# A change to a kernel

A Trainium2 kernel in raw Bass for eight cores. Each change is traced through the code before it is run; then its result is given, and at the end why.

## The inputs

From the reference program:

~~~python
D_MODEL = 1024
BATCH = 16
SEQ = 256
DEPTH = 4
DEC_BATCH = 4
DEC_SEQ = 1024
PAST_LEN = 256
GRID_W = 64
N_MIXERS = 2
N_DIFF_LAYERS = (DEPTH + 1) // 2
N_NA_LAYERS = DEPTH // 2
DIFF_DK = 64
DIFF_DV = 2 * DIFF_DK
DIFF_HEADS = D_MODEL // (2 * DIFF_DK)
NA_DH = 64
NA_HEADS = D_MODEL // NA_DH
NA_KH_MAX = 8
NA_KW = 16
NA_QB_W = 16
NA_KB_W = NA_QB_W + NA_KW
D_FF = 4 * D_MODEL
ROPE_BASE = 10000.0
EPS = 1e-6
NEG_INF = -1e30
def setup_inputs(seed: int = 0) -> dict:
    key = jax.random.key(seed)
    ks = jax.random.split(key, 40)
    def nrm(k, shape, scale=1.0):
        return jax.random.normal(k, shape, jnp.float32) * scale
    D = D_MODEL
    return {
        "x_prompt": nrm(ks[0], (BATCH, SEQ, D)),
        "x_sample": nrm(ks[1], (DEC_BATCH, DEC_SEQ, D)),
        "cache_diff_k": nrm(ks[2], (DEC_BATCH, N_DIFF_LAYERS, PAST_LEN, DIFF_HEADS, 2 * DIFF_DK)),
        "cache_diff_v": nrm(ks[3], (DEC_BATCH, N_DIFF_LAYERS, PAST_LEN, DIFF_HEADS, DIFF_DV)),
        "cache_na_k": nrm(ks[4], (DEC_BATCH, N_NA_LAYERS, PAST_LEN, NA_HEADS, NA_DH)),
        "cache_na_v": nrm(ks[5], (DEC_BATCH, N_NA_LAYERS, PAST_LEN, NA_HEADS, NA_DH)),
        "c": nrm(ks[6], (DEC_BATCH, D)),
        "c_ctx": nrm(ks[7], (D,)),
        "w_ada": nrm(ks[8], (DEPTH, D, 6 * D), 0.5 * D ** -0.5),
        "b_ada": nrm(ks[9], (DEPTH, 6 * D), 0.01),
        "norm_mix_g": 1.0 + nrm(ks[10], (DEPTH, D), 0.02),
        "norm_mlp_g": 1.0 + nrm(ks[11], (DEPTH, D), 0.02),
        "w_fc1": nrm(ks[12], (DEPTH, D, D_FF), D ** -0.5),
        "w_fc2": nrm(ks[13], (DEPTH, D_FF, D), D_FF ** -0.5),
        "w_qkv_diff": nrm(ks[14], (N_DIFF_LAYERS, D, 3 * D), D ** -0.5),
        "w_o_diff": nrm(ks[15], (N_DIFF_LAYERS, DIFF_HEADS * DIFF_DV, D), (DIFF_HEADS * DIFF_DV) ** -0.5),
        "q_norm_diff_g": 1.0 + nrm(ks[16], (N_DIFF_LAYERS, DIFF_DK), 0.02),
        "k_norm_diff_g": 1.0 + nrm(ks[17], (N_DIFF_LAYERS, DIFF_DK), 0.02),
        "lambda_q1": nrm(ks[18], (N_DIFF_LAYERS, DIFF_DK), 0.1),
        "lambda_k1": nrm(ks[19], (N_DIFF_LAYERS, DIFF_DK), 0.1),
        "lambda_q2": nrm(ks[20], (N_DIFF_LAYERS, DIFF_DK), 0.1),
        "lambda_k2": nrm(ks[21], (N_DIFF_LAYERS, DIFF_DK), 0.1),
        "subln_g": 1.0 + nrm(ks[22], (N_DIFF_LAYERS, DIFF_DV), 0.02),
        "w_qkv_na": nrm(ks[23], (N_NA_LAYERS, D, 3 * D), D ** -0.5),
        "w_o_na": nrm(ks[24], (N_NA_LAYERS, NA_HEADS * NA_DH, D), (NA_HEADS * NA_DH) ** -0.5),
        "q_norm_na_g": 1.0 + nrm(ks[25], (N_NA_LAYERS, NA_DH), 0.02),
        "k_norm_na_g": 1.0 + nrm(ks[26], (N_NA_LAYERS, NA_DH), 0.02),
        "rel_bias_na": nrm(ks[27], (N_NA_LAYERS, NA_HEADS, 2 * NA_KH_MAX - 1, 2 * NA_KW - 1), 0.1),
    }
~~~

## The kernel

This version passes the check below. Parts that the changes do not touch are left out, as marked.

~~~python
import math
from contextlib import ExitStack
import numpy as np
import concourse.bass as bass
import concourse.mybir as mybir
from concourse.bass_utils import run_bass_kernel_spmd
F32 = mybir.dt.float32
BF16 = mybir.dt.bfloat16
AF = mybir.ActivationFunctionType
ALU = mybir.AluOpType
AX = mybir.AxisListType
D = 1024
NT = 1024
DEPTH = 4
L_CTX = 256
EPS = 1e-6
MASKED = -30000.0
N_CORES = 8
NS = 4
def is_na(l):
    return l % 2 == 1
def spread(groups, extra):
    out = []
    for i, g in enumerate(groups):
        out += g + extra.get(i, [])
    return out
def late_norm(l, w, start):
    got = {start: [("nsq", l, w, 7, 1), ("nrs", l, w, 1)]}
    for i in range(4):
        got[start + 1 + i] = [("nap", l, w, 2 * i, 1), ("nap", l, w, 2 * i + 1, 1)]
    return got
def proj_order(l):
    groups, back = [], []
    for j in range(4):
        for hf in range(2):
            for i in range(2):
                for X in range(2):
                    g = (l, X, 2 * j + i, hf)
                    items = [("qk",) + g]
                    back.append(g)
                    if len(back) >= 2:
                        items.append(("qn",) + back[-2])
                        if is_na(l):
                            items.append(("qf",) + back[-2])
                        elif len(back) >= 3:
                            items.append(("qf",) + back[-3])
                    groups.append(items)
                groups.append([("v", l, j // 2, hf * 4 + (j % 2) * 2 + i)])
    tail = [("qn",) + back[-1]]
    tail += [("qf",) + back[-1]] if is_na(l) else [("qf",) + back[-2], ("qf",) + back[-1]]
    extra = late_norm(l, 0, 0) if l > 0 else {0: [("nrs", l, 0, 1)], **{
        1 + i: [("nap", l, 0, 2 * i, 1), ("nap", l, 0, 2 * i + 1, 1)] for i in range(4)}}
    if l == 0:
        for i in range(4):
            extra[12 + 8 * i] = extra.get(12 + 8 * i, []) + [("ada", 0, 4 + i)]
    if is_na(l):
        tail.append(("vex", l))
    return [("ones", l)] + spread(groups, extra) + tail
def diff_order(l):
    ada = [("ada", 0, s) for s in range(8, 12)] + [("ada", 1, s) for s in range(12)] if l == 0 else \
        [("ada", l + 1, s) for s in range(12)]
    tiles = [(u, kb) for u in range(16) for kb in range(10)]
    out = [("ds", l) + tiles[0], ("ds", l) + tiles[1]]
    for n, (u, kb) in enumerate(tiles):
        out.append(("dv", l, u, kb))
        if n + 2 < len(tiles):
            out.append(("ds", l) + tiles[n + 2])
        if kb == 1 and u < len(ada):
            out.append(ada[u])
        if u > 0 and kb in (1, 3, 6):
            out.append(("de", l, u - 1, {1: 1, 3: 2, 6: 3}[kb]))
        if kb == 9:
            out.append(("de", l, u, 0))
    return out, [[("de", l, 15, 1)], [("de", l, 15, 2)], [("de", l, 15, 3)]]
# ... lines 75 to 82 left out
    for n, it in enumerate(stream):
# ... lines 84 to 93 left out
    groups = [[("o", l, m, hf)] for hf in range(2) for m in range(8)]
    extra = {}
    for i, items in enumerate(late):
        extra[i] = list(items)
    for n in range(16):
        m, hf = n % 8, n // 8
        if (m, hf) != (7, 1):
            extra[n + 2 if n < 14 else 15] = extra.get(n + 2 if n < 14 else 15, []) + [("nsq", l, 1, m, hf)]
    extra[9] = extra[9] + [("nrs", l, 1, 0)]
# ... lines 103 to 105 left out
def mlp_order(l):
    pairs = [(s, hf) for s in (0, 1) for hf in (0,)] + [(s, 1) for s in (0, 1)]
    pairs += [(s, hf) for s in range(2, 8) for hf in range(2)]
    groups = [[("f1", l, 4 * s + m4, hf)] for s, hf in pairs for m4 in range(4)]
    extra = late_norm(l, 1, 0)
    if l + 1 < DEPTH and not is_na(l + 1):
        ada = [("ada", l + 1, s) for s in range(6, 12)]
    elif l + 2 < DEPTH and not is_na(l + 2):
        ada = [("ada", l + 2, s) for s in range(6)]
    else:
        ada = []
    for i, it in enumerate(ada):
        extra[20 + 8 * i] = [it]
    out = spread(groups, extra)
    if l + 1 < DEPTH:
        out.append(("modd", l + 1, 0))
    if l + 1 < DEPTH and is_na(l + 1):
        out += [("bt", l + 1, u) for u in range(2)]
    elif l + 1 < DEPTH:
        out.append(("tab", l + 1))
    parts = [(m, hf, q) for m in range(8) for hf in range(2) for q in range(4)]
    for m, hf, q in parts:
        out.append(("f2", l, m, hf, q))
        if l + 1 < DEPTH and q == 1 and (m, hf) != (0, 0):
            pm, phf = (m, 0) if hf == 1 else (m - 1, 1)
            out.append(("nsq", l + 1, 0, pm, phf))
            if (pm, phf) == (7, 0):
                out.append(("nrs", l + 1, 0, 0))
                out += [("nap", l + 1, 0, c, 0) for c in range(8)]
        if l + 1 == DEPTH and q == 3:
            out.append(("y", m, hf))
    return out
def whole_order():
    out = [("ada", 0, s) for s in range(4)]
    out += [("nsq", 0, 0, c, hf) for hf in range(2) for c in range(8)]
    out += [("modd", 0, 0), ("nrs", 0, 0, 0)] + [("nap", 0, 0, c, 0) for c in range(8)] + [("tab", 0)]
    for l in range(DEPTH):
        out += proj_order(l)
        att, late = na_order(l) if is_na(l) else diff_order(l)
        out += att + o_order(l, late) + mlp_order(l)
    return with_loads(out)
def slab_key(it):
    kind = it[0]
# ... lines 149 to 163 left out
    for n, it in enumerate(order):
# ... lines 165 to 171 left out
    for n, it in enumerate(order):
# ... lines 173 to 178 left out
NA_PARTS = {
# ... lines 180 to 185 left out
def build_program():
    nc = bass.Bass("TRN2", target_bir_lowering=False)
    order = whole_order()
    seen, nth, at = {}, {}, {}
    for n, it in enumerate(order):
        nth[it] = seen.get(it[0], 0)
# ... lines 192 to 194 left out
    for it in order:
# ... lines 196 to 198 left out
    for n, it in enumerate(order):
# ... lines 200 to 211 left out
    ring_a = {it: n for n, it in enumerate(
        i for i in order if i[0] in ("qk", "v") or (i[0] == "ada" and i[1] == 0 and 4 <= i[2] < 8))}
    ring_a_items = sorted(ring_a, key=lambda k: ring_a[k])
    a_layer = [sum(1 for i in ring_a_items if i[0] in ("qk", "v") and i[1] < l or i[0] == "ada" and l > 0)
               for l in range(DEPTH + 1)]
    stream_na = {}
    for l in (1, 3):
        for it in order:
# ... lines 220 to 222 left out
    def count(kind, it):
        return sum(1 for k in order[:at[it]] if k[0] == kind)
    kth = {}
    for it in order:
        if it[0] == "qf" and it[2] == 1:
            kth[it[1:]] = len(kth)
    def diff_nth(it):
        return nth[it] - 32 * (it[1] // 2)
    ada_before = {it: count("ada", it) for it in order if it[0] in ("modd", "qk", "qn", "v", "de")}
    ot_before = {it: sum(1 for k in order[:at[it]] if k[0] == "de" and k[3] == 3) for it in order if it[0] == "ada"}
    CONST_SP, CONST_POOL = 16 * 8, 16 * 5
    def din(name, shape):
        return nc.dram_tensor(name, list(shape), F32, kind="ExternalInput").ap()
    def dout(name, shape):
        return nc.dram_tensor(name, list(shape), F32, kind="ExternalOutput").ap()
# ... lines 238 to 265 left out
    with es:
        def sb(name, shape, dt):
            return es.enter_context(nc.sbuf_tensor(name, list(shape), dt))
        def sem(name):
            return es.enter_context(nc.semaphore(name))
        xT = sb("xT_sb", (128, 8, NT), F32)
        hT = sb("hT", (128, 8 * NT), BF16)
# ... lines 273 to 279 left out
        V1n = work[:, 0:8448].rearrange("p (t h e) -> p t h e", t=8, h=16)
        Vsn = work[:, 8448:16896].rearrange("p (t h e) -> p t h e", t=8, h=16)
        kX = work[:, 16896:18944].rearrange("p (h c n) -> p h c n", h=2, c=8)
        kT = work[:, 18944:27136].rearrange("p (c t) -> p c t", c=8)
        PT = [work[:, 27136 + i * 1024:27136 + (i + 1) * 1024] for i in range(6)]
# ... lines 285 to 329 left out
        ps = es.enter_context(nc.psum_tensor("ps", [128, 4096], F32))
# ... lines 331 to 333 left out
        ada_mm, ada_ok, modv_ok = sem("ada_mm"), sem("ada_ok"), sem("modv_ok")
# ... lines 335 to 339 left out
        q_t1, q_t2, q_t3, q_fin, k_bf, k_st = (sem("q_t1"), sem("q_t2"), sem("q_t3"), sem("q_fin"), sem("k_bf"),
                                               [sem("k_st0"), sem("k_st1")])
        v_mm, v_act, v_bf, v_st = sem("v_mm"), sem("v_act"), sem("v_bf"), [sem("v_st0"), sem("v_st1")]
        vex_ld, vex_ok, bt_ld = sem("vex_ld"), sem("vex_ok"), [sem("bt_ld%d" % i) for i in range(4)]
        sd_mm, ex_d, av_d, ed_c, ed_u, ed_s, ed_t, ed_q, ed_ss, ed_ln, ed_rs, ed_on, ed_tr, ot_d = [
            sem(k) for k in ("sd_mm", "ex_d", "av_d", "ed_c", "ed_u", "ed_s", "ed_t", "ed_q", "ed_ss", "ed_ln", "ed_rs",
                             "ed_on", "ed_tr", "ot_d")]
# ... lines 347 to 349 left out
        f1_mm, f1_relu, f1_sq, f2_mm, f2_dve = [sem(k) for k in ("f1_mm", "f1_relu", "f1_sq", "f2_mm", "f2_dve")]
        y_st = sem("y_st")
        def half(hf):
            return slice(hf * 512, (hf + 1) * 512)
        def bank(b):
            return ps[:, b * 512:(b + 1) * 512]
        def acc_d(a):
            return ps[:, (4 + a // 3) * 512 + (a % 3) * 130:(4 + a // 3) * 512 + (a % 3) * 130 + 129]
        def accs_d(b):
            na = (3, 3, 2)[b]
            return ps[:, (4 + b) * 512:(4 + b) * 512 + na * 130].rearrange("p (a n) -> p a n", n=130)[:, :, 0:129]
        def nsq_slot(it):
            return nsb[nth[it] % 4]
        def slab(it):
            return slabs[slab_buf[slab_key(it)]]
        def ring_bank(it):
            n = ring_a[it] - a_layer[it[1]]
            return (0, 1, 2, 3, 6, 7)[n % 6] if is_na(it[1]) else n % 4
        def ada_bank(it):
            return ring_bank(it) if it in ring_a else 7
        block = es.enter_context(nc.Block())
        @block.sync
        def sync_program(e):
            e.dma_start(out=condT[:], in_=cond_d).then_inc(const_sp, 16)
            e.dma_start(out=xT[:, :, half(0)], in_=x_d[:, :, half(0)]).then_inc(x_ld[0], 16)
            e.dma_start(out=badaT[:], in_=b_ada_d).then_inc(const_sp, 16)
            e.dma_start(out=gnorm[:], in_=gnorm_d).then_inc(const_sp, 16)
            e.dma_start(out=qkg[:], in_=qkg_d).then_inc(const_sp, 16)
            e.dma_start(out=subg[:], in_=subg_d).then_inc(const_sp, 16)
            e.dma_start(out=lamv[:], in_=lamv_d).then_inc(const_sp, 16)
            e.dma_start(out=onesf[:], in_=ones_d[0:64, :]).then_inc(const_sp, 16)
            e.dma_start(out=flag[:], in_=flag1_d).then_inc(const_sp, 16)
            e.dma_start(out=xT[:, :, half(1)], in_=x_d[:, :, half(1)]).then_inc(x_ld[1], 16)
            for it in order:
                kind, n = it[0], nth[it]
                if kind == "tab":
                    if n >= 1:
                        e.wait_ge(add_n, 48)
                    e.dma_start(out=tab[0], in_=cos_d).then_inc(tab_ld, 16)
                    e.dma_start(out=tab[1], in_=sin_d).then_inc(tab_ld, 16)
                elif kind == "bt":
                    l, u = it[1:]
                    if u < 2:
                        e.wait_ge(q_t1, 32 * (l // 2 + 1))
                        e.wait_ge(q_t2, 32 * (l // 2 + 1))
                    elif u < 4:
                        e.wait_ge(q_mm, 32 * (l + 1))
                        e.wait_ge(v_mm, 16 * (l + 1))
                    else:
                        e.wait_ge(add_n, 3 * (16 * (l // 2) + u - 3))
                    e.dma_start(out=bt[u % 4], in_=bias_d[l // 2, u].rearrange("p (h n) -> p h n", h=2)) \
                        .then_inc(bt_ld[u % 4], 16)
                elif kind == "v":
                    l, s, t = it[1:]
                    e.wait_ge(v_act, n + 1)
                    e.dma_start(out=nv_d[l][t * 128:(t + 1) * 128, half(s)], in_=vst[n % 2][:]) \
                        .then_inc(v_st[n % 2], 16)
                elif kind == "qf" and it[2] == 1:
                    l, X, c, hf = it[1:]
                    kk = kth[it[1:]]
                    e.wait_ge(q_fin, n + 1)
                    e.dma_start(out=nk_d[l, c][:, half(hf)], in_=kst[kk % 2]).then_inc(k_st[kk % 2], 16)
                elif kind == "vex":
                    l = it[1]
                    e.wait_ge(v_bf, 16 * (l + 1))
                    e.wait_ge(ones_ok, l + 1)
                    for h in range(2):
                        for g in range(4):
                            for r in range(4):
                                src = r * 16 if h == 0 else 64 + r * 16 + 8
                                dst = g * 32 + r * 8
                                e.dma_start(out=Vsn[dst:dst + 8, 2 + h], in_=V1n[src:src + 8, 4 * (1 - h) + g]) \
                                    .then_inc(vex_ld, 16)
                elif kind == "y":
                    m, hf = it[1:]
                    e.wait_ge(f2_dve, 16 * (DEPTH - 1) + 2 * m + hf + 1)
                    e.dma_start(out=y_d[:, m, half(hf)], in_=xT[:, m, half(hf)]).then_inc(y_st, 16)
            e.wait_ge(v_st[0], 16 * 8 * DEPTH)
            e.wait_ge(v_st[1], 16 * 8 * DEPTH)
            e.wait_ge(k_st[0], 16 * 8 * DEPTH)
            e.wait_ge(k_st[1], 16 * 8 * DEPTH)
            e.wait_ge(y_st, 16 * 16)
        @block.gpsimd
        def pool_program(e):
            def slab_free(key):
# ... lines 435 to 437 left out
                if it[0] == "ada":
                    e.wait_ge(ada_mm, nth[it] + 1)
                elif it[0] == "qk":
                    e.wait_ge(q_mm, nth[it] + 1)
                elif it[0] == "v":
                    e.wait_ge(v_mm, nth[it] + 1)
                elif it[0] == "o":
                    e.wait_ge(o_mm, nth[it] + 1)
                elif it[0] == "f1":
                    e.wait_ge(f1_mm, nth[it] + 1)
                else:
                    e.wait_ge(f2_mm, 16 * it[1] + 2 * it[2] + 2)
            src_of = {"ada": w_ada_d, "qk": w_qk_d, "v": w_v_d, "o": w_o_d, "f1": w_fc1_d, "f2": w_fc2_d}
            for it in order:
# ... lines 452 to 501 left out
                elif kind == "qf" and it[2] == 1:
                    l, X, c, hf = it[1:]
                    src = kst[kth[it[1:]] % 2]
                    ins = e.tensor_copy(out=kT[:, c, half(hf)], in_=src)._wait_ge(q_fin, n + 1)
                    if is_na(l):
                        src = src.rearrange("p (g b r e) -> p g b r e", g=4, b=2, r=4)
                        src = src[:, :, 0, :, 0:8] if hf == 1 else src[:, :, 1, :, 8:16]
                        ins = e.tensor_copy(out=kX[:, 1 - hf, c].rearrange("p (g r e) -> p g r e", g=4, r=4), in_=src)
                    ins.then_inc(k_bf, 1)
                elif kind == "de" and it[3] == 1:
                    U = 16 * (it[1] // 2) + it[2]
# ... lines 513 to 517 left out
        def pe_program(e):
            def ring_free(it):
                a = ring_a[it]
                l = it[1]
                n = a - a_layer[l]
                if n < 4:
                    if l >= 1:
                        e.wait_ge(f2_dve, 16 * (l - 1) + 12 + n + 1)
                    return
                if is_na(l) and n < 6:
                    e.wait_ge(ada_ok, ada_before[it])
                    return
                old = ring_a_items[a - (6 if is_na(l) else 4)]
                if old[0] == "v":
                    e.wait_ge(v_act, nth[old] + 1)
                elif old[0] == "ada":
                    e.wait_ge(ada_ok, nth[old] + 1)
                elif is_na(l):
                    e.wait_ge(q_fin, nth[("qf",) + old[1:]] + 1)
                else:
                    e.wait_ge(q_t1, diff_nth(old) + 1)
            e.wait_ge(const_sp, CONST_SP)
            e.wait_ge(const_pool, CONST_POOL)
            e.wait_ge(lam_p, 4)
            e.matmul(ps[:, 7 * 512:7 * 512 + 4], onesf[:, :], lamp[:, :], start=True, stop=True).then_inc(lam_mm, 1)
            for it in order:
                kind, n = it[0], nth[it]
# ... lines 545 to 547 left out
                if kind == "ada":
                    b = ada_bank(it)
# ... lines 550 to 552 left out
                    if it in ring_a:
                        ring_free(it)
                    else:
                        if n >= 1:
                            e.wait_ge(ada_ok, n)
                        if ot_before[it]:
                            e.wait_ge(ot_d, ot_before[it])
# ... lines 560 to 574 left out
                elif kind == "qk":
# ... lines 576 to 578 left out
                    for kc in range(8):
                        if X == 0 and c == 0:
                            e.wait_ge(n_h, nth["nap", l, 0, kc, hf] + 1)
                        ins = e.matmul(bank(ring_bank(it)), slab(it)[:, kc * 512 + col:kc * 512 + col + 128],
                                       h3[:, kc, half(hf)], start=kc == 0, stop=kc == 7)
# ... lines 584 to 624 left out
                elif kind == "dv":
                    l, u, kb = it[1:]
                    c, hq = u // 2, u % 2
                    U = 16 * (l // 2) + u
# ... lines 629 to 634 left out
                    for a in range(8):
# ... lines 636 to 639 left out
                        V = V1d if own else Vsd
                        ins = e.matmul(acc_d(a), PT[n % 6][:, m * 512 + qb * 128:m * 512 + (qb + 1) * 128],
# ... lines 642 to 644 left out
                elif kind == "de" and it[3] == 3:
                    l, u = it[1:3]
                    U = 16 * (l // 2) + u
                    if U >= 1:
                        e.wait_ge(ot_d, U)
                    e.wait_ge(ada_ok, ada_before[it])
                    e.wait_ge(ed_on, U + 1)
                    for qb in range(4):
# ... lines 653 to 655 left out
                elif kind == "ns":
                    l, u, k = it[1:]
                    c, h = u // 2, u % 2
                    R = stream_na[it]
# ... lines 660 to 692 left out
                elif kind == "nv":
                    l, u, k = it[1:]
                    c, h = u // 2, u % 2
                    U = 16 * (l // 2) + u
# ... lines 697 to 702 left out
                    for p in range(2):
# ... lines 704 to 706 left out
                        for qb, col, w, blk, every in parts:
                            if blk == "c":
                                V = Vsn[:, k, 2 * c + p, 0:65]
                            elif blk == "ex":
                                V = Vsn[:, 2 + h, 2 * c + p, 0:65]
                            elif every:
                                V = V1n[:, 4 * h + int(blk[1]), 2 * c + p, 0:65]
                            else:
                                V = Vsn[:, 3 + 2 * h + int(blk[1]), 2 * c + p, 0:65]
                            orow = slice(0, 128) if w == 128 else (slice(64, 128) if h == 0 else slice(0, 64))
                            o0 = (6 + p) * 512 + qb * 66
                            ins = e.matmul(ps[orow, o0:o0 + 65], PT[n % 6][:, p * 512 + col:p * 512 + col + w], V,
# ... lines 719 to 721 left out
                elif kind == "nt":
                    l, u = it[1:]
                    U = 16 * (l // 2) + u
                    R = stream_na[it]
                    if R >= 3:
                        e.wait_ge(ex_n, nth[na_slot[l, R - 3]] + 1)
                    e.wait_ge(en_on, U + 1)
                    for qb in range(4):
# ... lines 730 to 749 left out
                elif kind == "f1":
# ... lines 751 to 755 left out
                    for kc in range(8):
                        if f == 0:
                            e.wait_ge(n_h, nth["nap", l, 1, kc, hf] + 1)
                        ins = e.matmul(bank(n % 4), slab(it)[:, kc * 512 + (f % 4) * 128:kc * 512 + (f % 4) * 128 + 128],
                                       h3[:, kc, half(hf)], start=kc == 0, stop=kc == 7)
                    ins.then_inc(f1_mm, 1)
                elif kind == "f2":
                    l, m, hf, q = it[1:]
                    g = 16 * l + 2 * m + hf
                    if q == 0:
                        if g % 16 < 4:
                            e.wait_ge(f1_relu, 64 * l + 60 + g % 4 + 1)
                        else:
                            e.wait_ge(f2_dve, g - 3)
                    for kc in range(8 * q, 8 * q + 8):
                        if m == 0:
                            e.wait_ge(f1_sq, nth["f1", l, kc, hf] + 1)
                        ins = e.matmul(bank(g % 4), slab(it)[:, kc * 128:(kc + 1) * 128], h1T[:, kc, half(hf)],
                                       start=kc == 0, stop=kc == 31)
                    if q == 3:
                        ins.then_inc(f2_mm, 1)
        @block.scalar
        def act_program(e):
            e.wait_ge(const_sp, CONST_SP)
            e.activation(out=scb[:], in_=condT[:], func=AF.Silu).then_inc(scb_ok, 1)
            e.activation(out=lame[:], in_=ps[:, 7 * 512:7 * 512 + 4], func=AF.Exp)._wait_ge(lam_mm, 1).then_inc(lam_e, 1)
            for it in order:
                kind, n = it[0], nth[it]
                if kind == "nsq":
                    l, w, c, hf = it[1:]
                    if w == 1:
                        e.wait_ge(o_dve, nth["o", l, c, hf] + 1)
                        if c == 0 and hf == 0 and not is_na(l):
                            e.wait_ge(ed_ss, 16 * (l // 2 + 1))
                    elif l == 0:
                        e.wait_ge(x_ld[hf], 16)
                    else:
                        e.wait_ge(f2_dve, 16 * (l - 1) + 2 * c + hf + 1)
                    if n >= 4:
                        e.wait_ge(n_mm, n - 3)
                    e.activation(out=nsq_slot(it), in_=xT[:, c, half(hf)], func=AF.Square).then_inc(n_sq, 1)
                elif kind == "nrs":
                    l, w, hf = it[1:]
                    e.activation(out=rsn[hf], in_=bank(4 + hf), func=AF.Ln, bias=EPS, scale=1.0 / D) \
                        ._wait_ge(n_mm, nth["nsq", l, w, 7, hf] + 1).then_inc(n_ln, 1)
                    e.activation(out=rsn[hf], in_=rsn[hf], func=AF.Exp, scale=-0.5) \
                        ._wait_ge(n_ln, n + 1).then_inc(n_rs, 1)
                elif kind == "nap":
                    l, w, c, hf = it[1:]
                    if c == 0 and hf == 0:
                        e.wait_ge(modv_ok, nth["modd", l, w] + 1)
                    e.activation(out=h3[:, c, half(hf)], in_=tw[n % 2][:], func=AF.Identity,
                                 bias=modT[:, l, w * 24 + c:w * 24 + c + 1],
# ... lines 809 to 833 left out
                elif kind == "ds":
                    l, u, kb = it[1:]
                    if n % 160 == 0:
                        e.wait_ge(q_fin, 32 * (l + 1))
                        e.wait_ge(k_bf, 16 * (l + 1))
                        e.wait_ge(k_st[0], 16 * 8 * (l + 1))
                        e.wait_ge(k_st[1], 16 * 8 * (l + 1))
                    if n >= 6:
                        e.wait_ge(av_d, n - 5)
                    e.activation(out=PT[n % 6], in_=ps[:, 1024 * (n % 2):1024 * (n % 2) + 1024], func=AF.Exp,
                                 scale=0.125)._wait_ge(sd_mm, n + 1).then_inc(ex_d, 1)
                elif kind == "de" and it[3] == 2:
                    U = 16 * (it[1] // 2) + it[2]
# ... lines 847 to 850 left out
                elif kind == "ns":
                    l, u, k = it[1:]
                    R = stream_na[it]
                    if R == 0:
                        e.wait_ge(k_st[0], 16 * 8 * (l + 1))
                        e.wait_ge(k_st[1], 16 * 8 * (l + 1))
                        e.wait_ge(k_bf, 16 * (l + 1))
                    if n >= 6:
# ... lines 859 to 861 left out
                    e.activation(out=PT[n % 6], in_=ps[:, 1024 * (R % 3):1024 * (R % 3) + 1024], func=AF.Exp) \
# ... lines 863 to 869 left out
        def dve_program(e):
            e.wait_ge(const_sp, CONST_SP)
            for i in range(2):
                for j in range(2):
                    e.tensor_tensor(out=lamp[:, 2 * i + j:2 * i + j + 1], in0=lamv[:, 4 * i + 2 * j:4 * i + 2 * j + 1],
                                    in1=lamv[:, 4 * i + 2 * j + 1:4 * i + 2 * j + 2], op=ALU.mult).then_inc(lam_p, 1)
            e.tensor_scalar(qg8[:], qkg[:, 8:10], 0.125, None, op0=ALU.mult).then_inc(small_ok, 1)
            for i in range(2):
                lam_init = 0.8 - 0.6 * math.exp(-0.3 * 2 * i)
# ... lines 879 to 884 left out
            for it in order:
                kind, n = it[0], nth[it]
                if kind == "ada":
                    l, s = it[1:]
                    b = ada_bank(it)
                    e.tensor_tensor(out=modT[:, l, 4 * s:4 * s + 4], in0=ps[:, b * 512:b * 512 + 4],
                                    in1=badaT[:, 48 * l + 4 * s:48 * l + 4 * s + 4], op=ALU.add) \
                        ._wait_ge(ada_mm, n + 1).then_inc(ada_ok, 1)
                elif kind == "modd":
                    l, w = it[1:]
                    e.wait_ge(ada_ok, ada_before[it])
                    e.scalar_tensor_tensor(out=modv[:, l, 8 * w:8 * w + 8], in0=modT[:, l, 24 * w + 8:24 * w + 16],
                                           scalar=1.0, in1=gnorm[:, 16 * l + 8 * w:16 * l + 8 * w + 8],
# ... lines 898 to 931 left out
                elif kind == "qf":
                    l, X, c, hf = it[1:]
                    if X == 1:
                        kk = kth[it[1:]]
                        if kk >= 2:
                            e.wait_ge(k_bf, kk - 1)
                            e.wait_ge(k_st[kk % 2], 16 * (kk // 2))
                        dst = kst[kk % 2]
                    else:
# ... lines 941 to 943 left out
                        e.scalar_tensor_tensor(out=dst, in0=bank(ring_bank(("qk", l, X, c, hf))), scalar=g,
                                               in1=rs[n % 2][:], op0=ALU.mult, op1=ALU.mult) \
# ... lines 946 to 951 left out
                elif kind == "vex":
                    l = it[1]
                    e.tensor_scalar(Vsn[:, 2:4], Vsn[:, 2:4], flag[:, 0:1], None, op0=ALU.mult) \
                        ._wait_ge(vex_ld, 16 * 32 * (l // 2 + 1)).then_inc(vex_ok, 1)
                elif kind == "de":
# ... lines 957 to 959 left out
                    U = 16 * i + u
# ... lines 961 to 998 left out
                elif kind == "ns" and it[3] >= 2:
                    l, u, k = it[1:]
                    R = stream_na[it]
# ... lines 1002 to 1006 left out
                elif kind == "ne":
                    l, u = it[1:]
                    U = 16 * (l // 2) + u
# ... lines 1010 to 1016 left out
                    O = ps[:, 3072:4096].rearrange("p (h n) -> p h n", h=2)[:, :, 0:264]
                    O = O.rearrange("p h (b n) -> p h b n", n=66)
# ... lines 1019 to 1023 left out
                elif kind == "nt":
                    l, u = it[1:]
                    U = 16 * (l // 2) + u
# ... lines 1027 to 1037 left out
                elif kind == "f2" and it[4] == 3:
                    l, m, hf, q = it[1:]
                    g = 16 * l + 2 * m + hf
                    e.scalar_tensor_tensor(out=xT[:, m, half(hf)], in0=bank(g % 4), scalar=modT[:, l, 40 + m:41 + m],
                                           in1=xT[:, m, half(hf)], op0=ALU.mult, op1=ALU.add) \
                        ._wait_ge(f2_mm, g + 1).then_inc(f2_dve, 1)
    return nc
def _const_tables():
# ... lines 1046 to 1060 left out
def _token_order():
    half, g, b, r, e = np.meshgrid(np.arange(2), np.arange(4), np.arange(2), np.arange(4), np.arange(16),
                                   indexing="ij")
    return ((4 * g + r) * 64 + 32 * half + 16 * b + e).reshape(-1)
def _rope_tables(tokens):
    n_freq = 16
    freqs = (np.float32(10000.0) ** (-np.arange(n_freq, dtype=np.float32) / np.float32(n_freq))).astype(np.float32)
    ang_row = (tokens // 64).astype(np.float32)[None, :] * freqs[:, None]
    ang_col = (tokens % 64).astype(np.float32)[None, :] * freqs[:, None]
    ang = np.zeros((128, NT), np.float32)
    for p in range(128):
        d = p % 64
        ang[p] = ang_row[d % 16] if d < 32 else ang_col[d % 16]
    return np.cos(ang).astype(np.float32), np.sin(ang).astype(np.float32)
def _bias_tables(rel):
# ... lines 1076 to 1078 left out
    dq = 4 * (q // 128 - 1) + (q % 64) // 16
    for half in range(2):
        kcol = (32 * half + 16 * (p // 64) + p % 16)[:, None]
        krow = ((p % 64) // 16)[:, None]
        qcol = (32 * half + 16 * ((q % 128) // 64) + q % 16)[None, :]
# ... lines 1084 to 1087 left out
        parts = [(128, dr >= -4), (512, dr <= 3)]
# ... lines 1089 to 1092 left out
        qrow2 = (4 * (n // 64) + (n % 64) // 16)[None, :]
        qcol2 = ((16 if half == 0 else 32) + n % 16)[None, :]
# ... lines 1095 to 1109 left out
_NC_CACHE = {}
def kernel(x_prompt, x_sample, cache_diff_k, cache_diff_v, cache_na_k, cache_na_v, c, c_ctx,
# ... lines 1112 to 1118 left out
    def col_t(v, ncol):
        return np.asarray(v, np.float32).reshape(ncol, 128).T
    def slabs_of(w, n):
        w = np.asarray(w, np.float32)
        k, m = w.shape[0] // 128, w.shape[1] // n
        return w.reshape(k, 128, n, m).transpose(2, 1, 0, 3).reshape(n, 128, k * m)
# ... lines 1125 to 1154 left out
    def chunks_t(x):
        return f(x.T.reshape(8, 128, NT).transpose(1, 0, 2))
# ... lines 1157 to 1179 left out
    R = res.results
    def tokens_of(y):
        return y.transpose(2, 1, 0).reshape(NT, D)
# ... lines 1183 to 1186 left out
    def gather(per_core, H):
        out = np.concatenate([a.reshape(2, 4, 256, D).transpose(1, 0, 2, 3) for a in per_core], axis=0)
        return np.ascontiguousarray(out.reshape(16, 2, 256, H, D // H)).astype(np.float32)
    nk = [R[4 + g]["nk"].transpose(0, 3, 1, 2).reshape(DEPTH, NT, D) for g in range(4)]
    nv = [R[4 + g]["nv"] for g in range(4)]
# ... lines 1192 to 1194 left out
~~~

## The check

Each version is built for the chip and then run in the instruction-level simulator with its race detector on. The run must end, and the outputs must be finite and agree with the reference within bounds. A version can fail by a data race, a semaphore race, a deadlock, NaN or inf, wrong values, a read of memory that it has not written, or a refusal by the build. The simulator fills memory that was never written with NaN and refuses most reads of bytes that still belong to an earlier tile.

## Change 1, to the kernel above

~~~diff
--- before.py
+++ after.py
@@ -31,40 +31,44 @@
     return got
 def proj_order(l):
     groups, back = [], []
+    vs = [("v", l, s, t) for s in range(2) for t in range(8)]
+    nv = [3, 3, 3, 3, 2, 2, 0, 0]
     for j in range(4):
-        for hf in range(2):
-            for i in range(2):
-                for X in range(2):
-                    g = (l, X, 2 * j + i, hf)
-                    items = [("qk",) + g]
-                    back.append(g)
-                    if len(back) >= 2:
-                        items.append(("qn",) + back[-2])
-                        if is_na(l):
-                            items.append(("qf",) + back[-2])
-                        elif len(back) >= 3:
-                            items.append(("qf",) + back[-3])
-                    groups.append(items)
-                groups.append([("v", l, j // 2, hf * 4 + (j % 2) * 2 + i)])
+        blocks = [[(X, i, hf) for X in (1, 0) for i in range(2)] for hf in range(2)]
+        if j == 3:
+            blocks = [[(X, i, hf) for hf in range(2) for i in range(2)] for X in (1, 0)]
+        for b, block in enumerate(blocks):
+            here = [vs.pop(0) for _ in range(nv[2 * j + b])]
+            for n, (X, i, hf) in enumerate(block):
+                g = (l, X, 2 * j + i, hf)
+                items = [("qk",) + g]
+                back.append(g)
+                if len(back) >= 2:
+                    items.append(("qn",) + back[-2])
+                    if is_na(l):
+                        items.append(("qf",) + back[-2])
+                    elif len(back) >= 3:
+                        items.append(("qf",) + back[-3])
+                groups.append(items)
+                if n >= 1 and here:
+                    groups.append([here.pop(0)])
     tail = [("qn",) + back[-1]]
     tail += [("qf",) + back[-1]] if is_na(l) else [("qf",) + back[-2], ("qf",) + back[-1]]
     extra = late_norm(l, 0, 0) if l > 0 else {0: [("nrs", l, 0, 1)], **{
         1 + i: [("nap", l, 0, 2 * i, 1), ("nap", l, 0, 2 * i + 1, 1)] for i in range(4)}}
-    if l == 0:
-        for i in range(4):
-            extra[12 + 8 * i] = extra.get(12 + 8 * i, []) + [("ada", 0, 4 + i)]
     if is_na(l):
-        tail.append(("vex", l))
+        extra[43] = [("vex", l)]
+        tail.append(("vxm", l))
     return [("ones", l)] + spread(groups, extra) + tail
 def diff_order(l):
-    ada = [("ada", 0, s) for s in range(8, 12)] + [("ada", 1, s) for s in range(12)] if l == 0 else \
+    ada = [("ada", 0, s) for s in range(4, 12)] + [("ada", 1, s) for s in range(4)] if l == 0 else \
         [("ada", l + 1, s) for s in range(12)]
     tiles = [(u, kb) for u in range(16) for kb in range(10)]
     out = [("ds", l) + tiles[0], ("ds", l) + tiles[1]]
     for n, (u, kb) in enumerate(tiles):
-        out.append(("dv", l, u, kb))
         if n + 2 < len(tiles):
             out.append(("ds", l) + tiles[n + 2])
+        out.append(("dv", l, u, kb))
         if kb == 1 and u < len(ada):
             out.append(ada[u])
         if u > 0 and kb in (1, 3, 6):
@@ -103,37 +107,36 @@
     for i in range(4):
         extra[10 + i] = extra[10 + i] + [("nap", l, 1, 2 * i, 0), ("nap", l, 1, 2 * i + 1, 0)]
     return [("modd", l, 1)] + spread(groups, extra)
+F2_ORDER = [(m, hf) for m in range(6) for hf in range(2)] + [(6, 0), (7, 0), (6, 1), (7, 1)]
 def mlp_order(l):
     pairs = [(s, hf) for s in (0, 1) for hf in (0,)] + [(s, 1) for s in (0, 1)]
     pairs += [(s, hf) for s in range(2, 8) for hf in range(2)]
     groups = [[("f1", l, 4 * s + m4, hf)] for s, hf in pairs for m4 in range(4)]
     extra = late_norm(l, 1, 0)
-    if l + 1 < DEPTH and not is_na(l + 1):
-        ada = [("ada", l + 1, s) for s in range(6, 12)]
-    elif l + 2 < DEPTH and not is_na(l + 2):
-        ada = [("ada", l + 2, s) for s in range(6)]
-    else:
-        ada = []
-    for i, it in enumerate(ada):
-        extra[20 + 8 * i] = [it]
+    ada = {0: [("ada", 1, s) for s in range(4, 12)], 1: [("ada", 2, s) for s in range(12)]}.get(l, [])
+    cut = len(ada) // 2
+    for i, it in enumerate(ada[:cut]):
+        extra[20 + 7 * i] = [it]
     out = spread(groups, extra)
-    if l + 1 < DEPTH:
-        out.append(("modd", l + 1, 0))
+    late_modd = [("modd", l + 1, 0)] if l + 1 < DEPTH else []
     if l + 1 < DEPTH and is_na(l + 1):
         out += [("bt", l + 1, u) for u in range(2)]
     elif l + 1 < DEPTH:
         out.append(("tab", l + 1))
-    parts = [(m, hf, q) for m in range(8) for hf in range(2) for q in range(4)]
-    for m, hf, q in parts:
-        out.append(("f2", l, m, hf, q))
-        if l + 1 < DEPTH and q == 1 and (m, hf) != (0, 0):
-            pm, phf = (m, 0) if hf == 1 else (m - 1, 1)
-            out.append(("nsq", l + 1, 0, pm, phf))
-            if (pm, phf) == (7, 0):
-                out.append(("nrs", l + 1, 0, 0))
-                out += [("nap", l + 1, 0, c, 0) for c in range(8)]
-        if l + 1 == DEPTH and q == 3:
-            out.append(("y", m, hf))
+    for g, (m, hf) in enumerate(F2_ORDER):
+        for q in range(4):
+            out.append(("f2", l, m, hf, q))
+            if l + 1 < DEPTH and q == 1 and g > 0:
+                pm, phf = F2_ORDER[g - 1]
+                out.append(("nsq", l + 1, 0, pm, phf))
+                if (pm, phf) == (7, 0):
+                    out += late_modd
+                    out.append(("nrs", l + 1, 0, 0))
+                    out += [("nap", l + 1, 0, c, 0) for c in range(8)]
+            if l + 1 == DEPTH and q == 3:
+                out.append(("y", m, hf))
+        if g % 2 == 1 and cut + g // 2 < len(ada):
+            out.append(ada[cut + g // 2])
     return out
 def whole_order():
     out = [("ada", 0, s) for s in range(4)]
@@ -209,11 +212,9 @@
             slab_buf[key], slab_before[key] = b, in_buf[b][-1]
             in_buf[b].append(key)
         slab_load[key] = len(in_buf[slab_buf[key]])
-    ring_a = {it: n for n, it in enumerate(
-        i for i in order if i[0] in ("qk", "v") or (i[0] == "ada" and i[1] == 0 and 4 <= i[2] < 8))}
+    ring_a = {it: n for n, it in enumerate(i for i in order if i[0] in ("qk", "v"))}
     ring_a_items = sorted(ring_a, key=lambda k: ring_a[k])
-    a_layer = [sum(1 for i in ring_a_items if i[0] in ("qk", "v") and i[1] < l or i[0] == "ada" and l > 0)
-               for l in range(DEPTH + 1)]
+    a_layer = [48 * l for l in range(DEPTH)]
     stream_na = {}
     for l in (1, 3):
         for it in order:
@@ -226,6 +227,8 @@
     for it in order:
         if it[0] == "qf" and it[2] == 1:
             kth[it[1:]] = len(kth)
+    def f2_n(l, m, hf):
+        return 16 * l + F2_ORDER.index((m, hf))
     def diff_nth(it):
         return nth[it] - 32 * (it[1] // 2)
     ada_before = {it: count("ada", it) for it in order if it[0] in ("modd", "qk", "qn", "v", "de")}
@@ -365,8 +368,6 @@
         def ring_bank(it):
             n = ring_a[it] - a_layer[it[1]]
             return (0, 1, 2, 3, 6, 7)[n % 6] if is_na(it[1]) else n % 4
-        def ada_bank(it):
-            return ring_bank(it) if it in ring_a else 7
         block = es.enter_context(nc.Block())
         @block.sync
         def sync_program(e):
@@ -414,15 +415,13 @@
                     e.wait_ge(v_bf, 16 * (l + 1))
                     e.wait_ge(ones_ok, l + 1)
                     for h in range(2):
+                        src = 0 if h == 0 else 96
                         for g in range(4):
-                            for r in range(4):
-                                src = r * 16 if h == 0 else 64 + r * 16 + 8
-                                dst = g * 32 + r * 8
-                                e.dma_start(out=Vsn[dst:dst + 8, 2 + h], in_=V1n[src:src + 8, 4 * (1 - h) + g]) \
-                                    .then_inc(vex_ld, 16)
+                            e.dma_start(out=Vsn[32 * g:32 * g + 32, 2 + h], in_=V1n[src:src + 32, 4 * (1 - h) + g]) \
+                                .then_inc(vex_ld, 16)
                 elif kind == "y":
                     m, hf = it[1:]
-                    e.wait_ge(f2_dve, 16 * (DEPTH - 1) + 2 * m + hf + 1)
+                    e.wait_ge(f2_dve, f2_n(DEPTH - 1, m, hf) + 1)
                     e.dma_start(out=y_d[:, m, half(hf)], in_=xT[:, m, half(hf)]).then_inc(y_st, 16)
             e.wait_ge(v_st[0], 16 * 8 * DEPTH)
             e.wait_ge(v_st[1], 16 * 8 * DEPTH)
@@ -446,7 +445,7 @@
                 elif it[0] == "f1":
                     e.wait_ge(f1_mm, nth[it] + 1)
                 else:
-                    e.wait_ge(f2_mm, 16 * it[1] + 2 * it[2] + 2)
+                    e.wait_ge(f2_mm, f2_n(it[1], it[2], 1) + 1)
             src_of = {"ada": w_ada_d, "qk": w_qk_d, "v": w_v_d, "o": w_o_d, "f1": w_fc1_d, "f2": w_fc2_d}
             for it in order:
                 kind, n = it[0], nth[it]
@@ -504,9 +503,8 @@
                     src = kst[kth[it[1:]] % 2]
                     ins = e.tensor_copy(out=kT[:, c, half(hf)], in_=src)._wait_ge(q_fin, n + 1)
                     if is_na(l):
-                        src = src.rearrange("p (g b r e) -> p g b r e", g=4, b=2, r=4)
-                        src = src[:, :, 0, :, 0:8] if hf == 1 else src[:, :, 1, :, 8:16]
-                        ins = e.tensor_copy(out=kX[:, 1 - hf, c].rearrange("p (g r e) -> p g r e", g=4, r=4), in_=src)
+                        src = src.rearrange("p (g s n) -> p g s n", g=4, s=4)[:, :, 0 if hf == 1 else 3]
+                        ins = e.tensor_copy(out=kX[:, 1 - hf, c].rearrange("p (g n) -> p g n", g=4), in_=src)
                     ins.then_inc(k_bf, 1)
                 elif kind == "de" and it[3] == 1:
                     U = 16 * (it[1] // 2) + it[2]
@@ -530,8 +528,6 @@
                 old = ring_a_items[a - (6 if is_na(l) else 4)]
                 if old[0] == "v":
                     e.wait_ge(v_act, nth[old] + 1)
-                elif old[0] == "ada":
-                    e.wait_ge(ada_ok, nth[old] + 1)
                 elif is_na(l):
                     e.wait_ge(q_fin, nth[("qf",) + old[1:]] + 1)
                 else:
@@ -546,17 +542,14 @@
                 if key is not None:
                     e.wait_ge(slab_ld[slab_buf[key]], 16 * slab_load[key])
                 if kind == "ada":
-                    b = ada_bank(it)
+                    b = 7
                     if n == 0:
                         e.wait_ge(scb_ok, 1)
                         e.wait_ge(lam_e, 1)
-                    if it in ring_a:
-                        ring_free(it)
                     else:
-                        if n >= 1:
-                            e.wait_ge(ada_ok, n)
-                        if ot_before[it]:
-                            e.wait_ge(ot_d, ot_before[it])
+                        e.wait_ge(ada_ok, n)
+                    if ot_before[it]:
+                        e.wait_ge(ot_d, ot_before[it])
                     for m in range(4):
                         for kc in range(8):
                             ins = e.matmul(ps[:, b * 512 + m:b * 512 + m + 1],
@@ -577,7 +570,7 @@
                     ring_free(it)
                     col = (c % 2) * 128 + X * 256
                     for kc in range(8):
-                        if X == 0 and c == 0:
+                        if X == 1 and c == 0:
                             e.wait_ge(n_h, nth["nap", l, 0, kc, hf] + 1)
                         ins = e.matmul(bank(ring_bank(it)), slab(it)[:, kc * 512 + col:kc * 512 + col + 128],
                                        h3[:, kc, half(hf)], start=kc == 0, stop=kc == 7)
@@ -638,7 +631,7 @@
                             e.wait_ge(ed_c, 3 * (U - 1) + a // 3 + 1)
                         own = kb < 8 and kb // 2 == (4 * hq + qb) // 2
                         V = V1d if own else Vsd
-                        ins = e.matmul(acc_d(a), PT[n % 6][:, m * 512 + qb * 128:m * 512 + (qb + 1) * 128],
+                        ins = e.matmul(acc_d(a), PT[n % 160 % 6][:, m * 512 + qb * 128:m * 512 + (qb + 1) * 128],
                                        V[:, kb, c, 0:129], start=kb == 0 and a % 3 == 0, stop=kb == 9,
                                        skip_group_check=True)
                     ins.then_inc(av_d, 1)
@@ -715,7 +708,7 @@
                                 V = Vsn[:, 3 + 2 * h + int(blk[1]), 2 * c + p, 0:65]
                             orow = slice(0, 128) if w == 128 else (slice(64, 128) if h == 0 else slice(0, 64))
                             o0 = (6 + p) * 512 + qb * 66
-                            ins = e.matmul(ps[orow, o0:o0 + 65], PT[n % 6][:, p * 512 + col:p * 512 + col + w], V,
+                            ins = e.matmul(ps[orow, o0:o0 + 65], PT[n % 80 % 6][:, p * 512 + col:p * 512 + col + w], V,
                                            start=k == 0 and qb == 0, stop=k == 4 or (k == 3 and qb == 0 and w == 128),
                                            skip_group_check=True)
                     ins.then_inc(av_n, 1)
@@ -761,7 +754,7 @@
                     ins.then_inc(f1_mm, 1)
                 elif kind == "f2":
                     l, m, hf, q = it[1:]
-                    g = 16 * l + 2 * m + hf
+                    g = f2_n(l, m, hf)
                     if q == 0:
                         if g % 16 < 4:
                             e.wait_ge(f1_relu, 64 * l + 60 + g % 4 + 1)
@@ -790,7 +783,7 @@
                     elif l == 0:
                         e.wait_ge(x_ld[hf], 16)
                     else:
-                        e.wait_ge(f2_dve, 16 * (l - 1) + 2 * c + hf + 1)
+                        e.wait_ge(f2_dve, f2_n(l - 1, c, hf) + 1)
                     if n >= 4:
                         e.wait_ge(n_mm, n - 3)
                     e.activation(out=nsq_slot(it), in_=xT[:, c, half(hf)], func=AF.Square).then_inc(n_sq, 1)
@@ -836,11 +829,11 @@
                     if n % 160 == 0:
                         e.wait_ge(q_fin, 32 * (l + 1))
                         e.wait_ge(k_bf, 16 * (l + 1))
-                        e.wait_ge(k_st[0], 16 * 8 * (l + 1))
-                        e.wait_ge(k_st[1], 16 * 8 * (l + 1))
+                    if n % 160 in (4, 5):
+                        e.wait_ge(k_st[n % 160 - 4], 16 * 8 * (l + 1))
                     if n >= 6:
                         e.wait_ge(av_d, n - 5)
-                    e.activation(out=PT[n % 6], in_=ps[:, 1024 * (n % 2):1024 * (n % 2) + 1024], func=AF.Exp,
+                    e.activation(out=PT[n % 160 % 6], in_=ps[:, 1024 * (n % 2):1024 * (n % 2) + 1024], func=AF.Exp,
                                  scale=0.125)._wait_ge(sd_mm, n + 1).then_inc(ex_d, 1)
                 elif kind == "de" and it[3] == 2:
                     U = 16 * (it[1] // 2) + it[2]
@@ -852,14 +845,14 @@
                     l, u, k = it[1:]
                     R = stream_na[it]
                     if R == 0:
-                        e.wait_ge(k_st[0], 16 * 8 * (l + 1))
-                        e.wait_ge(k_st[1], 16 * 8 * (l + 1))
                         e.wait_ge(k_bf, 16 * (l + 1))
+                    if n % 80 in (4, 5):
+                        e.wait_ge(k_st[n % 80 - 4], 16 * 8 * (l + 1))
                     if n >= 6:
                         e.wait_ge(av_n, n - 5)
                     if k >= 2:
                         e.wait_ge(add_n, 3 * (16 * (l // 2) + u) + k - 1)
-                    e.activation(out=PT[n % 6], in_=ps[:, 1024 * (R % 3):1024 * (R % 3) + 1024], func=AF.Exp) \
+                    e.activation(out=PT[n % 80 % 6], in_=ps[:, 1024 * (R % 3):1024 * (R % 3) + 1024], func=AF.Exp) \
                         ._wait_ge(sn_mm, n + 1).then_inc(ex_n, 1)
                 elif kind == "f1":
                     if n >= 4:
@@ -886,7 +879,7 @@
                 kind, n = it[0], nth[it]
                 if kind == "ada":
                     l, s = it[1:]
-                    b = ada_bank(it)
+                    b = 7
                     e.tensor_tensor(out=modT[:, l, 4 * s:4 * s + 4], in0=ps[:, b * 512:b * 512 + 4],
                                     in1=badaT[:, 48 * l + 4 * s:48 * l + 4 * s + 4], op=ALU.add) \
                         ._wait_ge(ada_mm, n + 1).then_inc(ada_ok, 1)
@@ -949,10 +942,10 @@
                         e.wait_ge(q_rs, n + 1)
                         e.tensor_tensor(out=dst, in0=t2[r % 2], in1=rs[n % 2][:], op=ALU.mult) \
                             ._wait_ge(q_t3, r + 1).then_inc(q_fin, 1)
-                elif kind == "vex":
+                elif kind == "vxm":
                     l = it[1]
                     e.tensor_scalar(Vsn[:, 2:4], Vsn[:, 2:4], flag[:, 0:1], None, op0=ALU.mult) \
-                        ._wait_ge(vex_ld, 16 * 32 * (l // 2 + 1)).then_inc(vex_ok, 1)
+                        ._wait_ge(vex_ld, 16 * 8 * (l // 2 + 1)).then_inc(vex_ok, 1)
                 elif kind == "de":
                     l, u, part = it[1:]
                     c, hq = u // 2, u % 2
@@ -1037,7 +1030,7 @@
                         ._wait_ge(f1_relu, n + 1).then_inc(f1_sq, 1)
                 elif kind == "f2" and it[4] == 3:
                     l, m, hf, q = it[1:]
-                    g = 16 * l + 2 * m + hf
+                    g = f2_n(l, m, hf)
                     e.scalar_tensor_tensor(out=xT[:, m, half(hf)], in0=bank(g % 4), scalar=modT[:, l, 40 + m:41 + m],
                                            in1=xT[:, m, half(hf)], op0=ALU.mult, op1=ALU.add) \
                         ._wait_ge(f2_mm, g + 1).then_inc(f2_dve, 1)
@@ -1059,9 +1052,9 @@
             swap[m] = m - 16
     return ident, ones, bones, rr, swap
 def _token_order():
-    half, g, b, r, e = np.meshgrid(np.arange(2), np.arange(4), np.arange(2), np.arange(4), np.arange(16),
+    half, g, b, r, e = np.meshgrid(np.arange(2), np.arange(4), np.arange(4), np.arange(4), np.arange(8),
                                    indexing="ij")
-    return ((4 * g + r) * 64 + 32 * half + 16 * b + e).reshape(-1)
+    return ((4 * g + r) * 64 + 32 * half + 8 * b + e).reshape(-1)
 def _rope_tables(tokens):
     n_freq = 16
     freqs = (np.float32(10000.0) ** (-np.arange(n_freq, dtype=np.float32) / np.float32(n_freq))).astype(np.float32)
@@ -1076,11 +1069,11 @@
     p = np.arange(128)
     out = np.full((2, 16, 128, 2, 1024), MASKED, np.float32)
     q = np.arange(384)
-    dq = 4 * (q // 128 - 1) + (q % 64) // 16
+    dq = 4 * (q // 128 - 1) + (q % 32) // 8
     for half in range(2):
-        kcol = (32 * half + 16 * (p // 64) + p % 16)[:, None]
-        krow = ((p % 64) // 16)[:, None]
-        qcol = (32 * half + 16 * ((q % 128) // 64) + q % 16)[None, :]
+        kcol = (32 * half + 8 * (p // 32) + p % 8)[:, None]
+        krow = ((p % 32) // 8)[:, None]
+        qcol = (32 * half + 8 * ((q % 128) // 32) + q % 8)[None, :]
         cs = np.clip(qcol - 8, 0, 48)
         colok = (kcol >= cs) & (kcol < cs + 16)
         dr = krow - dq[None, :]
@@ -1090,8 +1083,8 @@
         xrow = (p2 // 8)[:, None]
         xcol = ((32 if half == 0 else 24) + p2 % 8)[:, None]
         n = np.arange(256)
-        qrow2 = (4 * (n // 64) + (n % 64) // 16)[None, :]
-        qcol2 = ((16 if half == 0 else 32) + n % 16)[None, :]
+        qrow2 = (4 * (n // 64) + (n % 32) // 8)[None, :]
+        qcol2 = ((16 if half == 0 else 32) + 8 * ((n % 64) // 32) + n % 8)[None, :]
         cs2 = np.clip(qcol2 - 8, 0, 48)
         rs2 = np.clip(qrow2 - 4, 0, 8)
         okx = (xcol >= cs2) & (xcol < cs2 + 16) & (xrow >= rs2) & (xrow < rs2 + 8)
~~~

### Trace

1. The hunks, in order.
- `proj_order`: K (X=1) before Q, `v` items drawn from `vs` by `nv`, `ada` items leave the projection, `vex` moves to group 43, new item `vxm`.
- `diff_order`: adas re-dealt, `ds` n+2 ahead of `dv` n.
- `mlp_order`: `F2_ORDER`, later `modd`, adas split between the f1 and f2 phases.
- `ring_a`, `a_layer`, `ada_bank`: ring holds only qk/v; ada always in bank 7.
- `f2_n` replaces `16*l + 2*m + hf` for `y`, `slab_free`, `nsq`, `f2`.
- `vex`: 8 DMAs of 32 partitions; the `kX` copy takes contiguous 32s; `vxm` scales.
- PE: ada waits, `n_h` under `X == 1`.
- `PT` index becomes `n % 160 % 6` or `n % 80 % 6`; `k_st` waits move to tiles 4 and 5.
- Host: token order and bias tables use 8-column blocks.

2. Projection list. `nv` sums to 16, so `vs` empties exactly. An nv=3 block is Q Q V Q V Q V: `n >= 1` gives three slots, so nothing of `here` is lost. For j<3 there are 24 qk + 16 v = 40 groups; j=3 gives groups 40..47. The total is 48 per layer, matching `a_layer = [48 * l ...]`. Group 43 exists, and all `v` items precede it.

3. Is hT ready for every reader? The first qk is X=1, c=0, hf=0, under `if X == 1 and c == 0`. Group 7 is X=1, c=0, hf=1 and waits for all eight hf=1 chunks. v t=0,1,2 follow the first wait; t=3,4,5 come after group 7's wait. The hf=1 `nap` items are emitted after groups 1..4, ahead of group 7 on every engine, so no cycle arises. All tokens are covered.

4. Ring, diff layers: the bank is n%4 and the wait is on `ring_a_items[a - 4]`. Positions 0.. are Q0 Q1 V Q2 V Q3 V Q4 Q5 V Q6 V Q7 V. Q4 (position 7) waits `q_t1` of Q2, position 3. Could that deadlock, since PE has then issued qn only up to Q2 and qf up to Q1? The `q_t1` producer is left out. The old layer 0 settles it: with an ada after group 12, its order was Q8, ada, Q9, v, Q10, so Q10 waited on Q8 with qn(8) issued and qf(8) not. That version ran to the end, so `q_t1` does not need qf. Q7 at position 12 waits on Q5, the same distance; v at 11 waits on Q4 with qn(5) already issued. No distance of one occurs. In j=3 the distance is four.

5. Ring, NA layers: six banks, wait on `q_fin` of a-6. Q4 at 7 waits on Q1, v at 9 on Q2, v at 11 on Q3; qf(k) is emitted with group k+1, earlier each time. First uses: n<4 waits `f2_dve` 16(l-1)+12+n+1; f2 index 12+n used bank n. n=4,5 take banks 6,7 and wait `ada_ok`. These hold.

6. Ada supply. Layer 0: s=0..3 at the start, 4..11 and layer 1's 0..3 in diff(0) (12 items, u<12). `modd(0,1)` opens `o_order` after them. mlp(0) carries (1,4..11): four after groups 20, 27, 34, 41 and four after g=1,3,5,7. mlp(1) carries all twelve of layer 2: six up to group 55, six after g=1..11. `modd(l+1,0)` comes at g=14, later than all. diff(2) supplies layer 3. Bank 7 against f2: f2 uses g%4 and the norms 4+hf, so no overlap. PE waits `ada_ok` n before each reuse, and `ot_d` for the transposes.

7. `F2_ORDER`: (6,0),(7,0),(6,1),(7,1) are indices 12..15. `nsq` for (7,0) sits at g=14, q=1 and waits `f2_dve` 16(l)+14, whose DVE item was emitted at g=13. `nrs` hf=0 then reads bank 4 while `nsq` (6,1) writes bank 5. Chunk 0 opens and chunk 7 closes each sum in both halves; (7,1) remains in `late_norm`. The f2 DVE writers of xT hf=0 all precede `nap` hf=0, ordered through `f2_dve`, ACT, `n_mm`, `n_rs`. Slab 6's last user is (6,1), index 14: `f2_n(l, 6, 1) + 1` = 16l+15, correct. For slab 7 it is 16l+16. `y` uses the same index.

8. Does Pool block on a slab whose last use needs later Pool work? `with_loads` and the allocation are left out. By first use the new sequence is qk0, v0, qk1, v1, qk2, qk3; v0 dies in j=1 and v1 in j=2, so lifetimes stay short. The m=6 and m=7 slabs overlap for four f2 groups only. No printed line closes a cycle; the placement remains unverified.

9. `ds`/`dv` swap. On PE, `ds` n+2 reuses score half n%2 once exp n is done; `dv` n needs exp n as well. ACT's exp n+2 waits `av_d` n-3, already issued. No mutual wait appears. `dv` (u,0) waits `ed_c` from `de` (u-1,0), emitted after (u-1,9).

10. PT slots. Reader and writer both use `n % 160 % 6` (and `n % 80 % 6`). Inside a layer, tile n reuses tile n-6's slot, matching `av_d >= n-5`. At n=160, the last diff-layer tile in slot 0 was tile 156, while the wait only covers 155 finished tiles. Is this a race? No: before layer 2, ACT has waited on `o_dve` and on f1/f2 products that PE issues after all those `dv` matmuls, and PE completes matmuls in program order.

11. `k_st` waits at tiles 4 and 5 are safe only if kst[0], kst[1] occupy PT[4], PT[5]. The kst definition is left out. PT[4] starts at 27136+4096=31232; two 512-column F32 buffers have exactly two slots' size, and the pairing `k_st[n % 160 - 4]` fits it. Pool's read is covered by `k_bf` at the first tile. Totals 128(l+1) per semaphore match 8 stores per layer each.

12. `vex`. Sync waits all `v_bf` and `ones_ok`; Pool's v items come before group 40 and need no sync item after `vex`. The semaphore total is 2*4 DMAs, `16 * 8 * (l // 2 + 1)`. DVE `vxm` waits the full count, as the Trainium skill's DMA page requires for landed data. Partitions 32g..32g+31 for g=0..3 fill all 128 in both tiles. Earlier contents of Vsn were consumed before the V1n rewrite that `v_bf` signals. `vex_ok` still rises once per NA layer.

13. Layout. Position in a tile is 32b+8r+e. h=0 takes b=0 of the other half (src 0), h=1 takes b=3 (src 96). The result index is 32g+8r+e, so `xrow = p2 // 8` and `xcol` 32 or 24 agree. `kX` takes s=0 for hf=1 and s=3 for hf=0, the same sets; 4*4*32=512. Key rows `(p % 32) // 8`, columns `8 * (p // 32) + p % 8`, and the queries agree. The extra block serves partitions 64..127 for h=0: b=2,3, columns 16..31, matching `qcol2`; h=1 serves b=0,1, columns 32..47. Prompt-core masks and host permutation are partly left out; the printed uses go through `_token_order`.

14. Legality: the Pool copy is SBUF to SBUF with a strided source and partitions from dim 0; the 32-partition DMAs keep partitions in dim 0. Nothing is refused by the printed lines.

15. Weighing. No certain fault is found. The riskiest new access is the exp write into PT[4]/PT[5], closed by the `k_st[n % 160 - 4]` wait if the unseen alias is as its sizes suggest; next comes Q4's ring wait on `q_t1`, closed by step 4. The forecast is a pass, with slab scheduling and the alias as residual risk.

Verdict before the run: it passes the check (chance of passing: 77 in 100).

### Result

The version passed the check. It also gave the right result on a Trainium2 chip.

## Why change 1 passed

A near version read memory that it had not written, or went out of bounds:

~~~text
RuntimeError: Attempt to read data for sbuf tensor hT (id: 7) accessed memory that's uninitialized
~~~

From that version to this one:

~~~diff
--- before.py
+++ after.py
@@ -571,5 +571,5 @@
                     col = (c % 2) * 128 + X * 256
                     for kc in range(8):
-                        if X == 0 and c == 0:
+                        if X == 1 and c == 0:
                             e.wait_ge(n_h, nth["nap", l, 0, kc, hf] + 1)
                         ins = e.matmul(bank(ring_bank(it)), slab(it)[:, kc * 512 + col:kc * 512 + col + 128],
~~~

The easiest place to break was PE's first read of `hT` in each half. `proj_order` used to loop `for X in range(2)`, so the first "qk" item was X=0, c=0 and `if X == 0 and c == 0` placed the `n_h` waits in front of it. The new blocks run `for X in (1, 0)`. For j=0 the first items are X=1 c=0, X=1 c=1, one "v", and only then X=0 c=0. The guard must therefore follow the order: `if X == 1 and c == 0` puts `e.wait_ge(n_h, nth["nap", l, 0, kc, hf] + 1)` before group 0 (hf=0) and again before group 7 (hf=1). Later "qk" and "v" items come after those waits on the same in-order engine.

The near version differs only in that guard. There, groups 0, 1 and 2 have no `n_h` wait ahead of them, so PE can read `h3` before ACT's "nap" writes. The message names `hT` as uninitialized. The reading item is not named; likely it is group 0 of layer 0, when `hT` has never been written. In later layers the missing wait could expose older contents at group 7 (not run).

The rule comes from the code: the wait belongs before the first reader in issue order. The message confirms it.

The trace in hindsight. The forecast was right; step 3 decided it, taking group 0 and group 7 as the first readers of each half.

False steps. Step 4, "In j=3 the distance is four": group 41 waits on group 37, a distance of three, and groups 40 and 42 wait on "v" items. Step 8, "overlap for four f2 groups only": uses of m=6 and m=7 overlap at indices 13 and 14, two groups.

Step 15 ranked the `PT` alias riskiest, while the near version broke at step 3's wait. Steps 8, 11 and 12 rested partly on left-out lines (slab placement, `kst`, `v_bf`); the result settles them only as far as simulator and chip both ran right.

To carry over. When a change reorders the work items of an engine, check that each wait guarded by an item's indices still sits on the first item that reads the buffer, for each half separately.
